# A change to a kernel

A Trainium2 kernel in Tile. Each change is traced through the code before it is run; then its result is given, and at the end why.

## The inputs

From the reference program:

~~~python
D_MODEL = 1024
BATCH = 1
SEQ = 512
DEPTH = 1
D_RNN = 1344
RNN_BLOCKS = 16
RNN_BLOCK_W = D_RNN // RNN_BLOCKS
RNN_CONV_W = 4
LRU_C = 8.0
N_HEADS = 16
N_KV = 4
HEAD_DIM = 64
GROUP = N_HEADS // N_KV
CMP_LEN = 32
CMP_STRIDE = 16
CMP_HIDDEN = 128
SEL_LEN = 64
N_SELECT = 16
WINDOW = 512
Q_BLOCK = 64
D_FF = 3 * D_MODEL
FFN_CONV_W = 3
EPS = 1e-6
NEG = -1e30
FORCE = 1e6
kernel_name = 'hybrid_rglru_nsa_convffn'
_drawn_inputs = setup_inputs
def setup_inputs(seed: int = 0) -> dict:
    key = jax.random.key(seed)
    k = jax.random.split(key, 28)
    def nrm(kk, shape, scale):
        return jax.random.normal(kk, shape, jnp.float32) * scale
    d, hd = D_MODEL, HEAD_DIM
    n_in = 2 * D_RNN + N_HEADS * hd + 6 * N_KV * hd + 3 * N_HEADS + 2 * d
    u = jax.random.uniform(k[9], (D_RNN,), jnp.float32, 0.9, 0.999)
    sg = u ** (1.0 / LRU_C)
    lam = jnp.log(sg) - jnp.log1p(-sg)
    return {
        'x': nrm(k[0], (BATCH, SEQ, d), 1.0),
        'norm1_g': 1.0 + nrm(k[1], (d,), 0.02),
        'w_in': nrm(k[2], (d, n_in), d ** -0.5),
        'rnn_conv_w': nrm(k[3], (RNN_CONV_W, D_RNN), RNN_CONV_W ** -0.5),
        'rnn_conv_b': nrm(k[4], (D_RNN,), 0.02),
        'rg_w_a': nrm(k[5], (RNN_BLOCKS, RNN_BLOCK_W, RNN_BLOCK_W), RNN_BLOCK_W ** -0.5),
        'rg_b_a': nrm(k[6], (D_RNN,), 0.02),
        'rg_w_x': nrm(k[7], (RNN_BLOCKS, RNN_BLOCK_W, RNN_BLOCK_W), RNN_BLOCK_W ** -0.5),
        'rg_b_x': nrm(k[8], (D_RNN,), 0.02),
        'lru_lambda': lam,
        'w_rnn_out': nrm(k[10], (D_RNN, d), D_RNN ** -0.5),
        'q_norm_g': 1.0 + nrm(k[11], (hd,), 0.02),
        'k_cmp_norm_g': 1.0 + nrm(k[12], (hd,), 0.02),
        'k_slc_norm_g': 1.0 + nrm(k[13], (hd,), 0.02),
        'k_win_norm_g': 1.0 + nrm(k[14], (hd,), 0.02),
        'cmp_pe_k': nrm(k[15], (CMP_LEN, hd), 0.1),
        'cmp_w1_k': nrm(k[16], (CMP_LEN * hd, CMP_HIDDEN), (CMP_LEN * hd) ** -0.5),
        'cmp_w2_k': nrm(k[17], (CMP_HIDDEN, hd), CMP_HIDDEN ** -0.5),
        'cmp_pe_v': nrm(k[18], (CMP_LEN, hd), 0.1),
        'cmp_w1_v': nrm(k[19], (CMP_LEN * hd, CMP_HIDDEN), (CMP_LEN * hd) ** -0.5),
        'cmp_w2_v': nrm(k[20], (CMP_HIDDEN, hd), CMP_HIDDEN ** -0.5),
        'w_attn_out': nrm(k[21], (N_HEADS * hd, d), (N_HEADS * hd) ** -0.5),
        'w_out': nrm(k[22], (d, d), d ** -0.5),
        'norm2_g': 1.0 + nrm(k[23], (d,), 0.02),
        'w_up': nrm(k[24], (d, 2 * D_FF), d ** -0.5),
        'ffn_conv_w': nrm(k[25], (FFN_CONV_W, 2 * D_FF), FFN_CONV_W ** -0.5),
        'ffn_conv_b': nrm(k[26], (2 * D_FF,), 0.02),
        'w_down': nrm(k[27], (D_FF, d), D_FF ** -0.5),
    }
def setup_inputs(seed=0):
    import zlib
    import numpy as np
    out = dict(_drawn_inputs(seed))
    spreads = {}
    factors = {'norm1_g': 6.662,
     'rg_b_a': 24.75,
     'rg_b_x': 8.0,
     'q_norm_g': 8.0,
     'k_cmp_norm_g': 50.155,
     'k_slc_norm_g': 8.0,
     'k_win_norm_g': 8.0,
     'cmp_pe_k': 8.0,
     'cmp_pe_v': 27.536,
     'norm2_g': 15.532,
     'ffn_conv_b': 15.375,
     'rnn_conv_b': 3.635}
    for name, (base, spread) in spreads.items():
        noise = np.random.default_rng([zlib.crc32(name.encode()), seed]).standard_normal(out[name].shape)
        drawn = base * np.exp(spread * noise) if base else spread * noise
        out[name] = jnp.asarray(drawn.astype(out[name].dtype))
    for name, factor in factors.items():
        out[name] = (out[name] * factor).astype(out[name].dtype)
    return out
~~~

## The kernel

This version passes the check below. Parts that the changes do not touch are left out, as marked.

~~~python
from contextlib import ExitStack, nullcontext
import numpy as np
import concourse.bass as bass
import concourse.tile as tile
from concourse import mybir
F32 = mybir.dt.float32
F32R = mybir.dt.float32r
I32 = mybir.dt.int32
AF = mybir.ActivationFunctionType
ALU = mybir.AluOpType
AX = mybir.AxisListType
PSUM = bass.MemoryType.PSUM
S = 512
D = 1024
D_RNN = 1344
D_FF = 3072
CH = 126
NCH = 11
NEG = -8e30
EPS = 1e-6
KO = D // 128
FC = D_FF // 128
# ... lines 23 to 26 left out
C_ID, C_ONE, C_MASK, C_CM, C_C01, C_BO, C_RM, C_HL = 0, 128, 256, 768, 896, 1024, 1026, 1030
NC_ = 1032
FILLS = [("q", 2), ("q", 3), ("qn", 1), ("k", 1), ("mga", 0), ("mga", 1), ("q", 4), ("q", 5), ("kf", 2), ("qn", 2),
         ("v", 1), ("mga", 2), ("q", 6), ("mga", 3), ("q", 7), ("qn", 3)]
# ... lines 31 to 42 stand in the diff
NPL = 6
DLAST = 2
SUM_AT, SUM_RATE = 20, ((43, 1.0), (66, 2.4), (82, 16.0), (116, 2.0), (999, 3.0))
WLEAD = 2
EARLY = "mmSSSmmSSmmm"
RNN_STEPS = ("rx0 rx1 rx2 rx3 rg0 rx4 rx5 rg1 scan0 rgate0 rgate1 rg2 rgate2 rgate3 rx6 gelu0 rx7 rgate4 rgate5 rg3 "
             "scan1 rx8 rx9 rgate6 rx10 rgate7 gelu1 rgate8 rg4 rg5 scan2 rgate9 gelu2")
# ... lines 50 to 55 stand in the diff
    p += [("w1v", 0, 1024), ("w1v", 1, 1024), ("q", 1, 1024), ("w2", 0, 192)]
    p += [("v0", 0, 912), ("v0", 1, 912), ("v0", 2, 608)]
    for k, c in FILLS:
        if k == "k":
            p += [("ks", c, 1024), ("kw", c, 1024)]
        elif k == "v":
            p += [("v1", 0, 1024), ("v1", 1, 1024)]
        elif k in ("q", "mga", "mgr"):
            p.append((k, c, 1024))
    p += [("ao", c, 1024) for c in range(8)]
# ... lines 66 to 77 stand in the diff
WIDX = {(n, c): i for i, (n, c, _) in enumerate(PLAN)}
def drain(g):
    while True:
        try:
# ... lines 82 to 86 left out
class Kern:
    def __init__(self, tc, nc, a, out):
        self.tc, self.nc, self.a, self.out = tc, nc, a, out
        self.wpos = 0
        self.wpri = 0
        self.pool_lo = False
# ... lines 93 to 99 stand in the diff
        raw = (rp or self.wp).tile([128, 1024], F32, name="wraw", bufs=1 if one else 2)
        hi = self.wp.tile([128, 1024], F32R, name="whi", bufs=3)
        lo = self.wp.tile([128, 1024], F32R, name="wlo", bufs=3)
        return raw, hi, lo
    def _wprep(self, i, rp=None, pri=None):
        nc = self.nc
        name, c, n = PLAN[i]
        more = self.rp2 if rp is None and i % 2 else None
        if name == "w2":
            raw = self.ea.tile([128, n], F32, name="w2r")
            hi, lo = (self.wp.tile([128, 1024], F32R, name=t, bufs=3) for t in ("whi", "wlo"))
        else:
# ... lines 112 to 118 stand in the diff
                 "u2": ((0, 512, s(0)), (512, 1024, s(1))),
                 "u3": ((0, 512, s(2)), (512, 1024, w[:, 512:1024]))}[name]
        else:
            q = ((0, n, w),)
        for o, e, src in q:
            dma = nc.sync.dma_start(raw[:, o:e], src)
        while self.sum_at <= i:
# ... lines 126 to 128 left out
        with self.tc.high_priority(self.wpri if pri is None else pri):
            self.last_hi = nc.scalar.copy(hi[:, :n], raw[:, :n])
            if self.pool_lo:
                for o in range(0, n, 256):
                    e = slice(o, min(o + 256, n))
                    nc.gpsimd.tensor_sub(lo[:, e], raw[:, e], hi[:, e].bitcast(F32))
            else:
                e = 512 if name == "rob" else n
                nc.vector.tensor_sub(lo[:, :e], raw[:, :e], hi[:, :e].bitcast(F32))
        if name == "rob":
            r = rows(NCH - 1)
            b = lambda x: x[:r, 512:].rearrange("p (m b c) -> p m b c", m=2, b=2)[:, :, 1]
            with self.tc.high_priority(HPRI):
                nc.vector.tensor_sub(b(hi), b(raw), b(hi).bitcast(F32))
        if name == "rg" and n == 1024:
            x = hi[:, 512:]
            with self.tc.high_priority(HPRI):
                nc.scalar.activation(x, x.bitcast(F32), AF.Copy, scale=self.cc[:, C_HL:C_HL + 1])
                nc.vector.scalar_tensor_tensor(x, lo[:, 512:].bitcast(F32), self.cc[:, C_HL + 1:C_HL + 2],
                                               x.bitcast(F32), ALU.mult, ALU.add)
        self.wready[(name, c)] = (hi, lo)
    def w(self, name, c, ahead=1):
        i = WIDX[(name, c)]
        while self.wpos <= min(i + ahead, len(PLAN) - 1):
            self._wprep(self.wpos)
            self.wpos += 1
        return self.wready.pop((name, c))
    def mm3(self, ps, wt, cols, rhs, first, last, rows=128):
        nc = self.nc
        wh, wl = (w[:rows, cols] for w in wt)
        xh, xl = (x[:rows] for x in rhs)
        nc.tensor.matmul(ps, wh, xh, start=first, stop=False)
        nc.tensor.matmul(ps, wh, xl, start=False, stop=False)
        nc.tensor.matmul(ps, wl, xh, start=False, stop=last)
    def proj_g(self, name, c):
        wt = self.w(name, c)
        ps = self.mmps()
        for k in range(KO):
            self.mm3(ps, wt, slice(128 * k, 128 * k + 128), (self.xh[:, k], self.xl[:, k]), k == 0, k == KO - 1)
            yield
        return ps
    def mmps(self):
        if self.early is None:
            return self.ps.tile([128, S], F32, name="mm", bufs=self.mmb)
        tag = EARLY[self.early]
        self.early += 1
        return self.ps.tile([128, S], F32, name="em", tag={"m": "mm", "S": "S"}[tag], bufs={"m": 2, "S": 3}[tag])
    def proj(self, name, c):
        return drain(self.proj_g(name, c))
    def split(self, hi, lo, src):
        self.nc.scalar.copy(hi, src)
        self.nc.vector.tensor_sub(lo, src, hi.bitcast(F32))
    def rsqrt(self, y, m, t):
        v = self.nc.vector
        v.tensor_scalar(y.bitcast(I32), m.bitcast(I32), -0.5, 1597463007.0, op0=ALU.mult, op1=ALU.add)
        v.tensor_mul(t, y, y)
        v.tensor_mul(t, t, m)
        v.scalar_tensor_tensor(t, t, -10.0 / 3, t, ALU.add, ALU.mult)
        v.scalar_tensor_tensor(y, t, 5.0, y, ALU.add, ALU.mult)
        v.tensor_mul(t, y, y)
        v.scalar_tensor_tensor(t, t, -0.5 * (3.0 / 8) ** 3, m, ALU.mult, ALU.mult)
        v.scalar_tensor_tensor(y, t, 1.5 * 3.0 / 8, y, ALU.add, ALU.mult)
    def norm_in(self, k, x, gcol):
        nc = self.nc
        g = self.pp[:, gcol + k:gcol + k + 1]
        nc.scalar.activation(self.xh[:, k], x, AF.Copy, scale=g)
        return nc.vector.scalar_tensor_tensor(self.xl[:, k], x, g, self.xh[:, k].bitcast(F32), ALU.mult, ALU.subtract)
    def norm_sq(self, k, x, pool):
# ... lines 197 to 200 left out
        else:
            sq = pool.tile([128, S], F32, name="sq", bufs=2)
            nc.scalar.activation(sq, x, AF.Square)
            nc.gpsimd.tensor_tensor(self.sqa, self.sqa, sq, ALU.add)
    def build(self):
        tc, nc, a = self.tc, self.nc, self.a
        tp = lambda name, **kw: tc.tile_pool(name=name, bufs=1, reuse_waits="tile", **kw)
        L = ExitStack()
        with L:
# ... lines 210 to 212 left out
            xp = self.xp = L.enter_context(tp("xp"))
            drp = self.drp = L.enter_context(tc.tile_pool(name="drp", bufs=1, space=bass.MemoryType.DRAM))
            self.mg = {}
            for n in ("mga", "mgr"):
                for c in range(8):
                    self.mg[n, c] = drp.tile([128, S], F32, name=f"{n}{c}")
# ... lines 219 to 225 left out
            self.xh = xp.tile([128, KO, S], F32R, name="xh")
            self.xl = xp.tile([128, KO, S], F32R, name="xl")
            R2 = ExitStack()
            with R2:
                with tp("at") as self.at, ExitStack() as at_ps, tc.manual_schedule(engines={mybir.EngineType.PE}):
                    self.ps = at_ps.enter_context(tp("psA", space=PSUM))
                    self.mmb = 2
# ... lines 233 to 239 left out
                    self.ot = otp.tile([128, KO, S], F32, name="ot")
# ... lines 241 to 250 left out
                self.ma = mgp.tile([128, KO, S], F32, name="ma")
                PB = ExitStack()
                self.ps = PB.enter_context(tp("psB", space=PSUM))
                self.mmb = 7
                with tp("xr") as self.xr:
                    self.attn_out()
            with tp("hgp", side="right") as self.hgp:
                self.hgh, self.hgl = {}, {}
                self.wpri = HPRI
                with tp("rnn") as self.rn:
# ... lines 261 to 268 stand in the diff
            with tp("ff") as self.ff, tc.manual_schedule(engines={mybir.EngineType.PE}):
                self.ffn()
            PB.close()
    def run(self, g):
        while True:
# ... lines 274 to 278 left out
    def norm1(self):
        nc, a, at = self.nc, self.a, self.ea
        self.queue = []
        self.gather = False
        self.ms_l = MS_L0
        x = at.tile([128, KO, S], F32, name="x")
# ... lines 285 to 287 left out
        wt = [self.wtiles(), self.wtiles()]
        n = 256
        c = [slice(n * j, n * j + n) for j in range(4)]
        for j in range(4):
            for i in range(2):
                nc.sync.dma_start(wt[i][0][:, c[j]], a["w"][i, :, c[j]])
# ... lines 294 to 298 left out
        for j in range(4):
            for i in range(2):
                k = 2 * j + i
                raw, hi, lo = wt[i]
                self.split(hi[:, c[j]], lo[:, c[j]], raw[:, c[j]])
                xl = self.norm_in(k, x[:, k], P_G1)
                if i == 1:
                    for kk in (k - 1, k):
                        for ps, w in zip(pss, wt):
                            self.mm3(ps, w[1:], slice(128 * kk, 128 * kk + 128), (self.xh[:, kk], self.xl[:, kk]),
                                     kk == 0, kk == KO - 1)
                if k == KO - 1:
# ... lines 311 to 314 left out
        for k in range(KO):
# ... lines 316 to 321 left out
            if k:
                with self.tc.issue_after(xl.ins):
                    nc.vector.tensor_tensor(sqa, sqa, sq, ALU.add)
        self.rstd2t = self.cst.tile([128, 4], F32, name="rstd2t")
        e = at.tile([128, 4, 128], F32, name="rse")
        def token_rstd():
            ms = msp[:, 0:8].rearrange("p (t c) -> p t c", t=4)
            for t in range(4):
                nc.tensor.matmul(ms[:, t], sqa[:, 128 * t:128 * t + 128], self.cc[:, C_ONE:C_ONE + 2],
# ... lines 331 to 333 left out
            with self.tc.high_priority(HPRI):
                nc.vector.tensor_scalar(m, ms[:, :, 0], 1.0 / D, EPS, op0=ALU.mult, op1=ALU.add)
                self.rsqrt(self.rstdt, m, w)
                nc.scalar.copy(e, self.rstdt.rearrange("p (t o) -> p t o", o=1).to_broadcast([128, 4, 128]))
            nc.vector.scalar_tensor_tensor(self.rstd2t, self.rstdt, 1.0 / 64, self.rstdt, ALU.mult, ALU.mult)
        def row_rstd():
# ... lines 340 to 342 left out
            with self.tc.high_priority(HPRI):
                nc.scalar.copy(self.rstd, pt)
        self.later(KO + MS1, token_rstd)
        self.later(KO + RT1, row_rstd)
        for c in range(2):
            pss.append(self.run(self.proj_g("vc", c)))
        return pss
    def before_heads(self, pss):
        nc, at = self.nc, self.at
        self.gkq = self.cst.tile([128, 3], F32, name="gkq")
        nc.vector.tensor_scalar(self.gkq, self.pp[:, P_KS:P_KS + 3], self.pp[:, P_QG:P_QG + 1], None, op0=ALU.mult)
# ... lines 354 to 373 left out
    def later(self, n, f, short=False):
        self.queue.append([n, f, short])
# ... lines 376 to 379 left out
    def due(self, n):
        while self.queue and self.queue[0][0] <= 0 and (n or not self.queue[0][2]):
# ... lines 382 to 385 left out
        return self.ps.tile(shape, F32, name="sp", tag=tag, bufs=n)
    def heads(self):
        fills = self.fills()
        self.ms_l = MS_L
        due = [0.0]
        def fill(n):
            due[0] += n
            while due[0] >= 1:
# ... lines 394 to 410 left out
        for h in range(16):
            nx = self.scores(h + 1) if h < 15 else iter(())
            at = self.attend(h, cur, mid)
            for step, ns in enumerate(STEPS):
# ... lines 415 to 420 left out
                for _ in range(ns):
                    next(nx, None)
                fill(FILL_RATE + FILL_MORE.get((h, step), 0))
            if h < 15:
                cur = drain(nx)
# ... lines 426 to 428 left out
    def fills(self):
        nc = self.nc
        for kind, c in FILLS:
            if kind == "q":
                yield from self.q_proj(c)
            elif kind == "qn":
                self.later(QN_L, lambda c=c: self.q_norm(c))
            elif kind == "k":
                yield from self.k_pair(c)
            elif kind == "kf":
                self.later(1, lambda c=c: self.k_fin(c, 0))
                self.later(4, lambda c=c: self.k_fin(c, 1))
            elif kind == "v":
                yield from self.v_pair(c)
            else:
                ps = yield from self.proj_g(kind, c)
                g = self.mgo.tile([128, S], F32, name="mgo", bufs=2)
                if kind == "mga":
                    nc.scalar.copy(g, ps)
# ... lines 448 to 451 left out
        nc, at = self.nc, self.ea
# ... lines 453 to 469 left out
        nc, at = self.nc, self.ea
        ch = getattr(self, "ch" + kind)
        ps = self.mmps()[:, 0:272].rearrange("p (s g i) -> p s g i", s=2, g=4)
# ... lines 473 to 500 left out
    def compress_out(self):
        nc, at, keep = self.nc, self.ea, self.at
        w2h, w2l = self.w("w2", 0)
        hk, (hv, hvl) = self.hk, self.hv
        ps = self.mmps()[:, 0:256].rearrange("p (g d) -> p g d", g=4)
# ... lines 506 to 514 left out
        ps = self.mmps()[:, 0:128]
# ... lines 516 to 523 left out
        def rest():
            ms = self.ps.tile([128, 128], F32, name="T", bufs=2)
            nc.tensor.matmul(ms, self.cc[:, C_ONE:C_ONE + 128], k2, start=True, stop=True)
            nc.vector.tensor_scalar(k2, ms, 1.0 / 128, EPS, op0=ALU.mult, op1=ALU.add)
            self.rsqrt(y, k2, t)
            nc.vector.scalar_tensor_tensor(kc, kc, self.gkq[:, 2:3], y, ALU.mult, ALU.mult)
            kv = kc.rearrange("p (g i) -> p g i", g=4)
            self.split(self.kcs[:, :, 0], self.kcs[:, :, 1], kv)
        self.later(2, rest)
    def head_ms(self, ps, dst):
        nc, at = self.nc, self.at
# ... lines 535 to 537 left out
        def rest():
            ms = self.short_ps([128, 4, 2])
            for t in range(4):
                nc.tensor.matmul(ms[:, t], sq[:, 128 * t:128 * t + 128], self.cc[:, C_BO:C_BO + 2], start=True, stop=True)
            nc.vector.tensor_copy(dst, ms)
        self.later(self.ms_l, rest, True)
    def head_rms(self, dst, msb, n, post):
        nc, at = self.nc, self.at
# ... lines 546 to 553 left out
        nc, at = self.nc, self.at
# ... lines 555 to 583 left out
        nc, at = self.nc, self.at
# ... lines 585 to 596 left out
        nc, at = self.nc, self.at
        ps = yield from self.proj_g("q", c)
# ... lines 599 to 613 left out
        nc, at = self.nc, self.at
# ... lines 615 to 646 left out
        nc, at = self.nc, self.at
# ... lines 648 to 650 left out
            ps = self.ps.tile([128, n], F32, name="mm", bufs=self.mmb)
# ... lines 652 to 661 left out
    def cmp_scores(self, g):
        nc, at = self.nc, self.at
        s = self.hd.tile([128, 4, 4, 32], F32, name="cs", bufs=1)
        lo = self.hd.tile([128, 4, 4, 32], F32, name="cl", bufs=1)
        for r2 in range(2):
            ps = self.ps.tile([128, 2, 4, 64], F32, name="S", bufs=3)
# ... lines 668 to 697 left out
    def cmp_probs(self, g):
        nc, at = self.nc, self.at
        p = self.cp
        T = self.ps.tile([128, S], F32, name="T", bufs=2)
# ... lines 702 to 715 left out
        nc, at = self.nc, self.at
# ... lines 717 to 729 left out
            ps = self.ps.tile([128, len(xs), n], F32, name="S", bufs=3)
# ... lines 731 to 749 left out
    def attend(self, h, s, mid):
        nc, at = self.nc, self.at
# ... lines 752 to 761 left out
        for bank in ([(0, 0)], [(0, 1), (0, 3)], [(1, 1), (1, 3)], [(1, 0)], [(0, 2), (1, 2)]):
            T = self.ps.tile([128, S], F32, name="T", bufs=2)
# ... lines 764 to 791 left out
        o = slice(64 * (h % 2), 64 * (h % 2) + 64)
        t = at.tile([128, S], F32, name="olo", tag="scr", bufs=2)
        nc.scalar.copy(t[0:64], O[64:128])
        nc.vector.tensor_tensor(self.ot[o, h // 2], O[0:64], t[0:64], ALU.add)
    def out_split(self, otl):
        self.oh = otl.tile([128, KO, S], F32R, name="oh")
        self.ol = otl.tile([128, KO, S], F32R, name="ol")
        for k in range(KO):
            self.split(self.oh[:, k], self.ol[:, k], self.ot[:, k])
    def renorm(self, k):
        nc = self.nc
        x = self.xr.tile([128, S], F32, name="xr", bufs=2)
# ... lines 804 to 806 left out
    def attn_out(self):
        nc, oh, ol = self.nc, self.oh, self.ol
        self.last_tab = self.last_exp
        for k in range(KO):
            nc.sync.dma_start(self.ma[:, k], self.mg["mga", k])
            nc.vector.tensor_mul(self.ma[:, k], self.ma[:, k], self.rstd)
            self.tab(self.ma[:, k], self.ma[:, k], AF.Sigmoid)
        for m in range(8):
            wt = self.w("ao", m)
            ps = self.ps.tile([128, S], F32, name="mm", bufs=self.mmb)
            for k in range(KO):
                self.mm3(ps, wt, slice(128 * k, 128 * k + 128), (oh[:, k], ol[:, k]), k == 0, k == KO - 1)
# ... lines 819 to 821 left out
            ins = nc.vector.tensor_mul(self.ma[:, m], ps, self.ma[:, m]).ins
            if m == 3:
                with self.tc.issue_after(ins):
                    self.c8 = self.lru_c8()
                    self.npw = self.cst.tile([128, 3 * FC + 8], F32, name="npw")
                    for j in range(3):
                        o = P_FW + (2 * j + 1) * FC
                        nc.vector.tensor_scalar(self.npw[:, j * FC:j * FC + FC], self.pp[:, o:o + FC], -1.0, None,
                                                op0=ALU.mult)
# ... lines 831 to 833 left out
    def lru_exp(self):
# ... lines 835 to 837 left out
        self.nc.vector.tensor_scalar(self.lt, lam, -1.0, None, op0=ALU.mult)
        self.nc.vector.tensor_tensor(self.lt, self.lt, lam, ALU.max)
        self.tab(self.ly, self.lt, AF.Exp, scale=-1.0)
    def lru_c8(self):
# ... lines 842 to 847 left out
        v.tensor_scalar(t, y, 2.0, None, op0=ALU.add)
# ... lines 849 to 851 left out
        v.tensor_scalar(y, t, 2.0 / 19, 2.0 / 17, op0=ALU.mult, op1=ALU.add)
        for n in range(15, 0, -2):
            v.tensor_mul(y, y, t)
            v.tensor_scalar(y, y, 2.0 / n, None, op0=ALU.add)
# ... lines 856 to 858 left out
        v.tensor_scalar(c8, t, 8.0, None, op0=ALU.mult)
        return c8
    def rnn(self):
# ... lines 862 to 866 left out
        def rx(c):
# ... lines 868 to 870 left out
            nc.scalar.copy(u[:, 3:], ps)
# ... lines 872 to 875 left out
            for j in range(3):
                nc.vector.scalar_tensor_tensor(xc, u[:, j:j + S], pc(P_CW, j * NCH + c), xc, ALU.mult, ALU.add)
            xch = rn.tile([128, S], F32R, name="xch", bufs=5)
            xcl = rn.tile([128, S], F32R, name="xcl", bufs=5)
            self.split(xch, xcl, xc)
            if (c ^ 1) < NCH:
                st[c ^ 1] = rn.tile([128, S], F32R, name="st", bufs=4)
                i = slice(0, 42) if c % 2 else slice(84, 126)
# ... lines 884 to 886 left out
        def gates(t, xs):
            wt = self.w("rg", t)
# ... lines 889 to 891 left out
            for o in range(n)[::-1]:
                for gi in range(2):
                    pss[o, gi] = self.ps.tile([128, S], F32, name="mm", bufs=self.mmb)
                    b = gi * n + o
                    self.mm3(pss[o, gi], wt, slice(128 * b, 128 * b + 128), xs[o][1:], True, n == 1, rows(2 * t + o))
            for o in range(n)[::-1]:
                c = 2 * t + o
                if n == 2:
                    for gi in range(2):
                        b = gi * n + o
                        nc.tensor.matmul(pss[o, gi], wt[0][0:126, 512 + 128 * b:640 + 128 * b], st[c][0:126],
# ... lines 903 to 908 left out
                res.append((c, r, iv))
            return res
        def scan(batch):
            av = {}
            for c, r, iv in batch:
# ... lines 914 to 918 left out
                nc.vector.scalar_tensor_tensor(r, tm, 1.0, r, ALU.add, ALU.mult)
            for c, r, iv in batch:
                self.tab(r, r, AF.Sqrt, scale=-1.0)
                nc.vector.tensor_mul(iv, iv, r)
                nc.vector.tensor_tensor_scan(iv, av[c], iv, 0.0, ALU.mult, ALU.add)
                hc[c] = iv
        def rgate(c):
            ps = self.proj("rgate", c)
            gs[c] = self.hgp.tile([128, S], F32, name="g", tag=f"l{c}")
            if c < 8:
                self.last_g = nc.scalar.copy(gs[c], ps)
            else:
                with self.tc.high_priority(HPRI):
# ... lines 932 to 934 left out
        def gelu(cs):
            for c in cs:
# ... lines 937 to 942 left out
                self.split(self.hgh[c][:n], self.hgl[c][:n], hg[:n])
                if c == NCH - 1:
                    self.hgb = self.hgp.tile([128, S], F32R, name="hgb")
                    nc.scalar.copy(self.hgb[:n], hg[:n])
# ... lines 947 to 949 left out
        for step in RNN_STEPS:
# ... lines 951 to 953 left out
            elif kind == "rg":
                hs[n] = gates(n, [xs[c] for c in range(2 * n, min(2 * n + 2, NCH))])
            elif kind == "scan":
                scan(sum((hs[t] for t in range(2 * n, 2 * n + 2)), []))
            elif kind == "rgate":
                rgate(n)
            else:
                gelu(range(4 * n, min(4 * n + 4, NCH)))
# ... lines 962 to 973 stand in the diff
            part(m, w, range(8))
        for step in MERGE:
            kind, m = step[:-1], int(step[-1])
            if kind == "roa":
                early(m)
            elif kind == "rob":
                wh, wl = self.w("rob", m)
            elif kind == "a":
                o = 256 * (m % 2)
                part(m, (wh[:, o:], wl[:, o:]), range(8, NCH - 1))
            else:
                for b, x in enumerate((self.hgh[NCH - 1], self.hgb)):
# ... lines 986 to 1010 stand in the diff
            nc.tensor.matmul(ms[:, t], self.sqa[:, 128 * t:128 * t + 128], self.cc[:, C_ONE:C_ONE + 2],
                             start=True, stop=True)
        small = lambda n: mr.tile([128, 4], F32, name=n)
        m, y, w = small("rsm"), small("rsy"), small("rsw")
        e = mr.tile([128, 4, 128], F32, name="rse")
        with self.tc.high_priority(HPRI):
            nc.vector.tensor_scalar(m, ms[:, :, 0], 1.0 / D, EPS, op0=ALU.mult, op1=ALU.add)
            self.rsqrt(y, m, w)
            nc.scalar.copy(e, y.rearrange("p (t o) -> p t o", o=1).to_broadcast([128, 4, 128]))
        ps.append(self.proj("up", FC))
        with self.tc.high_priority(HPRI):
            pt = self.ps.tile([128, S], F32, name="mm", bufs=self.mmb)
            for t in range(4):
                nc.tensor.transpose(pt[:, 128 * t:128 * t + 128], e[:, t], self.ident)
# ... lines 1025 to 1030 stand in the diff
        def first(j, h):
            if h == 0:
                self.ws[j] = self.drp.tile([128, 2048], F32, name=f"ws{j}")
            o = slice(64 * h, 64 * h + 64)
# ... lines 1035 to 1041 stand in the diff
                    first(js[n], h)
                    yield
            if 0 <= n - 1 < len(js):
                add(js[n - 1], slice(0, 64), a["wa"][js[n - 1]])
            if 0 <= n - 2 < len(js):
# ... lines 1047 to 1053 stand in the diff
        pc = lambda base, c: self.pp[:, base + c:base + c + 1]
        nu = 2 * FC
        f = [ff.tile([128, 8, S], F32, name="f0")]
        fs = lambda j: f[j // 8][:, j % 8]
        npw = self.npw
        def conv(src, c, neg=False):
            tap = lambda j: npw[:, j * FC + c - FC:j * FC + c - FC + 1] if neg else pc(P_FW, j * nu + c)
            y = ff.tile([128, S], F32, name="y", bufs=4)
            nc.scalar.activation(y, src, AF.Identity, bias=pc(P_FB, c), scale=tap(2))
            for j in (1, 0):
                n = 2 - j
                nc.vector.scalar_tensor_tensor(y[:, n:], src[:, 0:S - n], tap(j), y[:, n:], ALU.mult, ALU.add)
            return y
        def plain(c):
            ps = self.up0.pop(0) if self.up0 else self.proj("up", c)
            nc.vector.tensor_mul(ps, ps, self.rstd)
# ... lines 1070 to 1076 stand in the diff
            self.split(*SB[name], src)
        def prep(x, tmp):
            for k in range(KO):
                nc.vector.scalar_tensor_tensor(x[:, k], self.xn[:, k], pc(P_G2, k), self.rstd, ALU.mult, ALU.mult)
                if k % 4 == 3:
                    yield
            lo, hi = slice(0, 256), slice(256, 512)
            b11, b12, b21, b22 = x[:, 0:4, lo], x[:, 0:4, hi], x[:, 4:8, lo], x[:, 4:8, hi]
            t = lambda: tmp.tile([128, 4, 256], F32, name="t", bufs=3)
            op("b11", b11)
            t1 = t()
            nc.vector.tensor_sub(t1, b11, b12)
            yield
            op("t1", t1)
            t2 = t()
            nc.vector.scalar_tensor_tensor(t2, t1, -1.0, b22, ALU.mult, ALU.subtract)
            yield
            op("t2", t2)
            t3 = t()
            nc.vector.tensor_sub(t3, b22, b12)
            yield
            op("t3", t3)
            op("b22", b22)
            yield
            op("b21", b21)
            t4 = t()
            nc.vector.scalar_tensor_tensor(t4, t2, -1.0, b21, ALU.mult, ALU.subtract)
# ... lines 1104 to 1141 stand in the diff
        with self.tc.tile_pool(name="xt", bufs=1, reuse_waits="tile") as xt:
            x = xt.tile([128, KO, S], F32, name="xs")
            steps = prep(x, xt)
            for j in range(NPL):
# ... lines 1146 to 1148 left out
                gated(j, yg, plain(FC + j))
                next(steps, None)
            for _ in steps:
                pass
        f += [self.xp.tile([128, 8, S], F32, name="f" + t, tag=t) for t in ("xh", "xl")]
# ... lines 1154 to 1162 stand in the diff
    def down(self, fd, fs):
        nc = self.nc
        ps = [self.ps.tile([128, S], F32, name="mm", bufs=self.mmb) for _ in range(7)]
        ps.append(self.ps.tile([128, S], F32, name="misc"))
        ops = {}
        def get(k):
            w = self.w("dn", k, 2 if k < 2 else 1)
            h, l = (fd.tile([128, S], F32R, name=n, bufs=4) for n in ("fh", "fl"))
            nc.scalar.copy(h, fs(k))
            with self.tc.issue_after(self.last_sum.ins):
                nc.vector.tensor_sub(l, fs(k), h.bitcast(F32))
            ops[k] = (w, (h, l))
        def mm(m, k):
            w, x = ops[k]
            self.mm3(ps[m], w, slice(128 * m, 128 * m + 128), x, k == 0, k == FC - 1)
        get(0)
        get(1)
        for ms in (range(0, 4), range(4, 8)):
            for k in range(2):
                for m in ms:
                    mm(m, k)
        for k in range(2, FC - DLAST):
            get(k)
            for m in range(8):
                mm(m, k)
        for k in range(FC - DLAST, FC):
            get(k)
        for m in range(8):
            for k in range(FC - DLAST, FC):
                mm(m, k)
            o = self.ff.tile([128, S], F32, name="y", bufs=4)
            nc.vector.tensor_add(o, ps[m], self.xn[:, m])
            nc.sync.dma_start(self.out[:, m], o)
def lay_out(i):
    f = np.float32
    w_in = np.asarray(i["w_in"])
    sizes = [D_RNN, D_RNN, 1024] + [256] * 6 + [48, 1024, 1024]
    names = ["rx", "rgate", "q", "kc", "vc", "ks", "vs", "kw", "vw", "ng", "mgr", "mga"]
    wi, o = {}, 0
    for n, s in zip(names, sizes):
        wi[n] = w_in[:, o:o + s]
        o += s
    def kmaj(w):
        return w.reshape(-1, 128, w.shape[1]).transpose(1, 0, 2)
    chans = [slice(CH * c, min(CH * c + CH, D_RNN)) for c in range(NCH)]
    ro = np.zeros((128, NCH, 1024), f)
    for c, s in enumerate(chans):
        ro[:s.stop - s.start, c] = i["w_rnn_out"][s]
    def gate_block(w, co, ci):
        z = np.zeros((128, 128), f)
        for n in range(16):
            a0, a1 = max(84 * n, chans[ci].start), min(84 * n + 84, chans[ci].stop)
            b0, b1 = max(84 * n, chans[co].start), min(84 * n + 84, chans[co].stop)
            if a0 < a1 and b0 < b1:
                z[a0 - chans[ci].start:a1 - chans[ci].start, b0 - chans[co].start:b1 - chans[co].start] = \
                    w[n, a0 - 84 * n:a1 - 84 * n, b0 - 84 * n:b1 - 84 * n]
# ... lines 1219 to 1224 stand in the diff
            w = wi[n][:, chans[c]]
            if n == "rx":
                more = wi["rgate"][:, 1260:1304] if c == NCH - 1 else wi["rgate"][:, 1304 + 2 * c:1306 + 2 * c]
            else:
                more = wi["rgate"][:, 1324 + 2 * c:1326 + 2 * c]
            b = kmaj(np.concatenate([w, more], 1))
        elif n in ("q", "kc", "vc", "ks", "kw", "mgr", "mga"):
            b = kmaj(wi[n][:, 128 * c:128 * c + 128])
        elif n == "v0":
            v = np.concatenate([wi["vs"][:, :128], wi["vw"][:, :128], wi["ng"]], 1)
            b = kmaj(v)[:, 3 * c:3 * c + 3]
        elif n == "v1":
            v = np.concatenate([wi["vs"][:, 128:], wi["vw"][:, 128:]], 1)
            b = kmaj(v)[:, 4 * c:4 * c + 4]
        elif n in ("w1k", "w1v"):
            b = kmaj(np.asarray(i["cmp_w1_" + n[2]]))[:, 8 * c:8 * c + 8]
        elif n == "w2":
            w2k, w2v = np.asarray(i["cmp_w2_k"]), np.asarray(i["cmp_w2_v"])
            b = np.concatenate([w2k, w2k, w2v], 1)
        elif n == "ao":
            b = kmaj(np.asarray(i["w_attn_out"])[:, 128 * c:128 * c + 128])
        elif n == "rg":
            cs = range(2 * c, min(2 * c + 2, NCH))
            b = [gate_block(np.asarray(i[w]), co, co) for w in ("rg_w_a", "rg_w_x") for co in cs]
            if len(cs) == 2:
                for w in ("rg_w_a", "rg_w_x"):
                    for co in cs:
                        z = gate_block(np.asarray(i[w]), co, co ^ 1)
                        k = slice(84, 126) if co % 2 else slice(0, 42)
# ... lines 1254 to 1286 stand in the diff
    pp[:, P_G1:P_G1 + 8] = np.asarray(i["norm1_g"]).reshape(8, 128).T
    pp[:, P_G2:P_G2 + 8] = np.asarray(i["norm2_g"]).reshape(8, 128).T
    for col, n in ((P_KS, "k_slc_norm_g"), (P_KW, "k_win_norm_g"), (P_KC, "k_cmp_norm_g"), (P_QG, "q_norm_g")):
        pp[:, col] = np.tile(np.asarray(i[n]), 2)
    for c, s in enumerate(chans):
# ... lines 1292 to 1298 left out
    nu = 2 * FC
    for j in range(3):
        pp[:, P_FW + j * nu:P_FW + (j + 1) * nu] = np.asarray(i["ffn_conv_w"])[j].reshape(nu, 128).T
    pp[:, P_FB:P_FB + nu] = np.asarray(i["ffn_conv_b"]).reshape(nu, 128).T
    cc = np.zeros((128, NC_), f)
# ... lines 1304 to 1310 left out
    cc[:, C_CM:C_CM + 128] = np.where(ok, 0.0, NEG).reshape(128, 128)
    cc[:, C_C01:C_C01 + 128] = ok.reshape(128, 128)
# ... lines 1313 to 1317 left out
    def pe_pad(pe):
        p = np.asarray(pe).reshape(2, 8, 2, 64).transpose(2, 3, 1, 0).reshape(128, 1, 8, 2)
        z = np.zeros((128, 4, 8, 3), f)
        z[..., :2] = p
# ... lines 1322 to 1328 stand in the diff
    from concourse.bass_utils import run_bass_kernel_spmd
    nc = bacc.Bacc("TRN2", target_bir_lowering=False, num_devices=1)
    arrays = lay_out(inputs)
    aps = {k: nc.dram_tensor("in_" + k, v.shape, mybir.dt.from_np(v.dtype), kind="ExternalInput").ap()
           for k, v in arrays.items()}
    out = nc.dram_tensor("out_0", (128, KO, S), F32, kind="ExternalOutput").ap()
# ... lines 1335 to 1337 left out
    y = np.asarray(r.results[0]["out_0"])
    return np.ascontiguousarray(y.transpose(1, 0, 2).reshape(D, S).T)[None]
~~~

## The check

Each version is built for the chip and then run in the instruction-level simulator with its race detector on. The run must end, and the outputs must be finite and agree with the reference within bounds. A version can fail by a data race, a semaphore race, a deadlock, NaN or inf, wrong values, a read of memory that it has not written, or a refusal by the build. The simulator fills memory that was never written with NaN and refuses most reads of bytes that still belong to an earlier tile. Tile gives a tile its slot at its first write; tiles of one tag take their slots in the order in which the code first writes them, while other ready work may be reordered; a deadlock over slots is found when the kernel is built.

## Change 1, to the kernel above

~~~diff
--- before.py
+++ after.py
@@ -31,12 +31,12 @@
 FILLS += [("mga", 4), ("kf", 3)] + [("mga", c) for c in range(5, 8)] + [("mgr", c) for c in range(8)]
 FILL_RATE = 1.8
 PRO = 5
-FILL_MORE = {(0, 0): 2, (0, 1): 1.5, (1, 5): 0.8, (4, 0): 0.8, (4, 1): 1.5, (4, 2): 1.2, (4, 3): 0.5, (7, 3): 1, (8, 0): 2, (12, 1): 2}
+FILL_MORE = {(0, 0): 2, (0, 1): 1.5, (1, 5): 0.8, (4, 0): 0.8, (4, 1): 1.5, (4, 2): 1.2, (4, 3): 0.5, (7, 3): 1, (8, 0): 2, (12, 1): 2, (14, 5): 1, (15, 0): 1}
 FILL_CP = 1.2
 LAG = 2
 STEPS = (1, 1, 2, 2, 0, 0)
 CMP_AT, CSTEP = 3, 4
-MS_L0, MS_L, KL1, KL2, QN_L = 4, 3, 12, 14, 6
+MS_L0, MS_L, KL1, KL2, QN_L = 4, 3, 14, 16, 6
 MS1, RT1, SQ_W = 2, 8, 4
 VP0 = 4
 HPRI = 200
@@ -50,6 +50,7 @@
 RNN_STEPS = [(s.rstrip("0123456789"), int(s.lstrip("abcdefghijklmnopqrstuvwxyz"))) for s in RNN_STEPS.split()]
 MERGE = ("roa0 roa1 roa2 rob0 a0 a1 roa3 b0 b1 roa4 rob1 a2 b2 roa5 a3 b3 roa6 rob2 a4 b4 a5 b5 roa7 rob3 "
          "a6 b6 a7 b7").split()
+MP = [4 * (m % 2) + m // 2 for m in range(8)]
 def weight_plan():
     p = [("kc", 0, 1024), ("kc", 1, 1024), ("vc", 0, 1024), ("vc", 1, 1024)]
     p += [("ks", 0, 1024), ("kw", 0, 1024), ("w1k", 0, 1024), ("w1k", 1, 1024), ("q", 0, 1024)]
@@ -66,12 +67,15 @@
     p += [(k, c, 256 if (k, c) == ("rg", 5) else 1024) for k, c in RNN_STEPS if k not in ("scan", "gelu")]
     for step in MERGE:
         p += [(step[:3], int(step[3:]), 1024)] if step[:2] == "ro" else []
-    p += [("wo", c, 1024) for c in range(8)]
+    def pairs(a, b):
+        q = [("u1", a, 1024), ("u2", a, 1024)]
+        for j in range(a, b):
+            q += [("u1", j + 1, 1024), ("u2", j + 1, 1024)] * (j + 1 < b) + [("u3", j, 1024), ("u4", j, 512)]
+        return q
+    p += pairs(FC, FC + 4)
     for j in range(NPL):
         p += [("up", j, 1024), ("up", FC + j, 1024)]
-    p += [("u1", NPL, 1024), ("u2", NPL, 1024)]
-    for j in range(NPL, FC):
-        p += [("u1", j + 1, 1024), ("u2", j + 1, 1024)] * (j + 1 < FC) + [("u3", j, 1024), ("u4", j, 512)]
+    p += pairs(NPL, FC)
     p += [("dn", c, 1024) for c in range(24)]
     return p
 PLAN = weight_plan()
@@ -93,7 +97,7 @@
         self.wready = {}
         self.sum_steps = self.sums()
         self.sum_at = SUM_AT
-        self.sum_done = NPL - 1
+        self.sum_done = set()
         self.rp2 = None
     def wtiles(self, rp=None, one=True):
         one = one and rp is not None
@@ -112,7 +116,7 @@
             raw, hi, lo = self.wtiles(rp or more, more is None)
         w = self.a["w"][i, :, :n]
         if name in ("u1", "u2", "u3"):
-            while self.sum_done < c:
+            while c not in self.sum_done:
                 next(self.sum_steps)
             s = lambda n: self.ws[c][32 * n:32 * n + 32].rearrange("r (p x) -> (r p) x", p=4)
             q = {"u1": ((0, 512, w[:, 0:512]), (512, 1024, s(3))),
@@ -261,8 +265,6 @@
                     self.rnn()
                 self.wpri = 0
                 with tp("mrg") as self.mr:
-                    self.mh = self.mr.tile([128, KO, S], F32R, name="mh")
-                    self.ml = self.mr.tile([128, KO, S], F32R, name="ml")
                     self.merge()
                     self.xn = mgp.tile([128, KO, S], F32, name="xn", tag="ma")
                     self.w_out()
@@ -962,12 +964,44 @@
     def merge(self):
         nc, mr = self.nc, self.mr
         sg, ps = {}, {}
+        mr.tile([128, 8], F32, name="mpad")
+        SB = self.SB = {}
+        for n, (t, h) in enumerate([(t, h) for t in ("b11", "t1", "t2", "t3", "b22", "b21", "t4") for h in "hl"]):
+            if n < 6:
+                if n % 3 == 0:
+                    tag = "xh" if n == 0 else "xl"
+                    room = self.xp.tile([128, KO * S], F32R, name="m" + tag, tag=tag)
+                o = 8 + 1024 * (n % 3)
+                x = room[:, o:o + 1024].rearrange("p (k t) -> p k t", k=4)
+            else:
+                x = mr.tile([128, 4, 256], F32R, name="m" + t + h)
+            SB.setdefault(t, []).append(x)
+        def op(name, k, src):
+            h, l = SB[name]
+            self.split(h[:, k], l[:, k], src)
+        def prep(k, x1, x2):
+            lo, hi = slice(0, 256), slice(256, 512)
+            v = nc.vector
+            if x2 is None:
+                op("b11", k, x1[:, lo])
+                v.tensor_sub(x1[:, lo], x1[:, lo], x1[:, hi])
+                op("t1", k, x1[:, lo])
+                return
+            t2 = mr.tile([128, 256], F32, name="mt", bufs=2)
+            v.scalar_tensor_tensor(t2, x1[:, lo], -1.0, x2[:, hi], ALU.mult, ALU.subtract)
+            op("t2", k, t2)
+            v.tensor_sub(x1[:, hi], x2[:, hi], x1[:, hi])
+            op("t3", k, x1[:, hi])
+            op("b22", k, x2[:, hi])
+            op("b21", k, x2[:, lo])
+            v.scalar_tensor_tensor(t2, t2, -1.0, x2[:, lo], ALU.mult, ALU.subtract)
+            op("t4", k, t2)
         def part(m, w, cs):
             for i, c in enumerate(cs):
                 self.mm3(ps[m], w, slice(128 * i, 128 * i + 128), (self.hgh[c], self.hgl[c]), c == 0, False, CH)
         def early(m):
             sg[m] = mr.tile([128, S], F32, name="sg", bufs=5)
-            nc.sync.dma_start(sg[m], self.mg["mgr", m])
+            nc.sync.dma_start(sg[m], self.mg["mgr", MP[m]])
             w = self.w("roa", m)
             self.tab(sg[m], sg[m], AF.Sigmoid)
             ps[m] = self.ps.tile([128, S], F32, name="mm", bufs=self.mmb)
@@ -986,25 +1020,29 @@
                     i = 512 + 256 * (m % 2) + 128 * b
                     nc.tensor.matmul(ps[m], wh[:CH, i:i + 128], x[:CH], start=False, stop=(b == 1))
                 nc.vector.tensor_mul(sg[m], ps[m], sg[m])
-                nc.vector.tensor_add(sg[m], sg[m], self.ma[:, m])
-                self.split(self.mh[:, m], self.ml[:, m], sg[m])
+                nc.vector.tensor_add(sg[m], sg[m], self.ma[:, MP[m]])
+                prep(m // 2, sg[m - m % 2], sg[m] if m % 2 else None)
     def w_out(self):
         nc, mr = self.nc, self.mr
-        for m in range(8):
-            wt = self.w("wo", m)
-            ps = self.ps.tile([128, S], F32, name="mm", bufs=self.mmb)
-            for k in range(KO):
-                self.mm3(ps, wt, slice(128 * k, 128 * k + 128), (self.mh[:, k], self.ml[:, k]), k == 0, k == KO - 1)
-            xr = mr.tile([128, S], F32, name="xr", bufs=2)
-            nc.sync.dma_start(xr, self.a["x"][:, m])
-            nc.vector.tensor_add(self.xn[:, m], ps, xr)
+        man = self.tc.manual_schedule(engines={mybir.EngineType.PE})
+        man.__enter__()
+        def rest(j, r0, r1):
+            self.rest(j, r0, r1)
+            for m, r, f in ((2 * (j - FC), r0, nc.vector.tensor_add), (2 * (j - FC) + 1, r1, nc.vector.tensor_sub)):
+                xr = mr.tile([128, S], F32, name="xr", bufs=2)
+                nc.sync.dma_start(xr, self.a["x"][:, m])
+                f(self.xn[:, m], xr, r)
+        with self.tc.tile_pool(name="sd", bufs=1, reuse_waits="tile") as self.sd:
+            part = self.seed(FC, 3)
+            for j in range(FC, FC + 4):
+                nx = self.seed(j + 1) if j + 1 < FC + 4 else None
+                rest(j, *part)
+                part = nx
         for m in range(8):
             self.norm_in(m, self.xn[:, m], P_G2)
         for m in range(8):
             self.norm_sq(m, self.xn[:, m], mr)
         self.wpri = HPRI
-        man = self.tc.manual_schedule(engines={mybir.EngineType.PE})
-        man.__enter__()
         ps = [self.proj("up", 0)]
         ms = self.ps.tile([128, S], F32, name="misc")[:, 0:8].rearrange("p (t c) -> p t c", t=4)
         for t in range(4):
@@ -1025,6 +1063,47 @@
             nc.scalar.copy(self.rstd, pt)
         man.__exit__(None, None, None)
         self.up0 = ps
+    def prod(self, ps, w, o, name, start=False, ks=range(4)):
+        nc = self.nc
+        for k in ks:
+            c = slice(o + 128 * k, o + 128 * k + 128)
+            xh, xl = (x[:, k] for x in self.SB[name])
+            nc.tensor.matmul(ps, w[0][:, c], xh, start=start and k == 0, stop=False, skip_group_check=True)
+            nc.tensor.matmul(ps, w[0][:, c], xl, start=False, stop=False, skip_group_check=True)
+            nc.tensor.matmul(ps, w[1][:, c], xh, start=False, stop=(k == 3), skip_group_check=True)
+    def seed(self, j, late=4):
+        nc = self.nc
+        r0 = self.ps.tile([128, S], F32, name="mm", bufs=self.mmb)
+        r1 = self.ps.tile([128, S], F32, name="mm", bufs=self.mmb)
+        a, d, c, e = r0[:, 0:256], r0[:, 256:512], r1[:, 0:256], r1[:, 256:512]
+        w = self.w("u1", j, WLEAD)
+        self.prod(a, w, 0, "b11", True)
+        if late == 4:
+            self.prod(c, w, 512, "t2", True)
+            w = self.w("u2", j, WLEAD)
+            self.prod(d, w, 512, "t1")
+            self.prod(e, w, 0, "t3")
+        else:
+            w2 = self.w("u2", j, WLEAD)
+            self.prod(d, w2, 512, "t1")
+            for ks in (range(late), range(late, 4)):
+                self.prod(c, w, 512, "t2", True, ks)
+                self.prod(e, w2, 0, "t3", False, ks)
+        with self.tc.high_priority(HPRI):
+            ad = self.sd.tile([128, S], F32, name="ad", bufs=2)
+            ac = self.sd.tile([128, 256], F32, name="ac", bufs=2)
+            nc.scalar.copy(ad, r0)
+            nc.vector.tensor_tensor(ac, c, ad[:, 0:256], ALU.add)
+            nc.vector.tensor_tensor(d, d, ac, ALU.add)
+            nc.vector.tensor_tensor(c, e, ac, ALU.add)
+            self.last_sum = nc.vector.tensor_tensor(e, c, ad[:, 256:512], ALU.add)
+        return r0, r1
+    def rest(self, j, r0, r1):
+        w = self.w("u3", j, WLEAD)
+        self.prod(r0[:, 256:512], w, 0, "b22")
+        self.prod(r0[:, 0:256], w, 512, "b21")
+        w = self.w("u4", j, WLEAD)
+        self.prod(r1[:, 0:256], w, 0, "t4")
     def sums(self):
         nc, a = self.nc, self.a
         self.ws = {}
@@ -1035,7 +1114,7 @@
             nc.sync.dma_start(self.ws[j][o], a["wi"][j, o])
         def add(j, o, src):
             nc.gpsimd.dma_start(self.ws[j][o], src, accum_op=ALU.add, max_dma_last_dim=8192)
-        js = list(range(NPL, FC))
+        js = [*range(FC, FC + 4), *range(NPL, FC)]
         for n in range(len(js) + 3):
             for h in range(2):
                 if n < len(js):
@@ -1047,7 +1126,7 @@
                 add(js[n - 2], slice(96, 128), self.ws[js[n - 2]][32:64])
             if 0 <= n - 3 < len(js):
                 add(js[n - 3], slice(64, 96), self.ws[js[n - 3]][96:128])
-                self.sum_done = js[n - 3]
+                self.sum_done.add(js[n - 3])
             yield
     def ffn(self):
         nc, ff = self.nc, self.ff
@@ -1070,7 +1149,8 @@
             return conv(ps, c)
         def gated(j, yg, yv):
             nc.gpsimd.tensor_mul(fs(j), yg, yv)
-        SB = {}
+        SB = self.SB = {}
+        self.sd = ff
         ff.tile([128, 8], F32, name="opad")
         def op(name, src):
             SB[name] = [ff.tile([128, 4, 256], F32R, name=name + h) for h in ("h", "l")]
@@ -1104,38 +1184,8 @@
             yield
             op("t4", t4)
             yield
-        def prod(ps, w, o, name, start=False):
-            for k in range(4):
-                c = slice(o + 128 * k, o + 128 * k + 128)
-                xh, xl = (x[:, k] for x in SB[name])
-                nc.tensor.matmul(ps, w[0][:, c], xh, start=start and k == 0, stop=False, skip_group_check=True)
-                nc.tensor.matmul(ps, w[0][:, c], xl, start=False, stop=False, skip_group_check=True)
-                nc.tensor.matmul(ps, w[1][:, c], xh, start=False, stop=(k == 3), skip_group_check=True)
-        def seed(j):
-            r0 = self.ps.tile([128, S], F32, name="mm", bufs=self.mmb)
-            r1 = self.ps.tile([128, S], F32, name="mm", bufs=self.mmb)
-            a, d, c, e = r0[:, 0:256], r0[:, 256:512], r1[:, 0:256], r1[:, 256:512]
-            w = self.w("u1", j, WLEAD)
-            prod(a, w, 0, "b11", True)
-            prod(c, w, 512, "t2", True)
-            w = self.w("u2", j, WLEAD)
-            prod(d, w, 512, "t1")
-            prod(e, w, 0, "t3")
-            with self.tc.high_priority(HPRI):
-                ad = ff.tile([128, S], F32, name="ad", bufs=2)
-                ac = ff.tile([128, 256], F32, name="ac", bufs=2)
-                nc.scalar.copy(ad, r0)
-                nc.vector.tensor_tensor(ac, c, ad[:, 0:256], ALU.add)
-                nc.vector.tensor_tensor(d, d, ac, ALU.add)
-                nc.vector.tensor_tensor(c, e, ac, ALU.add)
-                self.last_sum = nc.vector.tensor_tensor(e, c, ad[:, 256:512], ALU.add)
-            return r0, r1
         def rest(j, r0, r1):
-            w = self.w("u3", j, WLEAD)
-            prod(r0[:, 256:512], w, 0, "b22")
-            prod(r0[:, 0:256], w, 512, "b21")
-            w = self.w("u4", j, WLEAD)
-            prod(r1[:, 0:256], w, 0, "t4")
+            self.rest(j, r0, r1)
             yg = conv(r0, j)
             nc.scalar.activation(yg, yg, AF.Gelu_apprx_tanh)
             gated(j, yg, conv(r1, FC + j, True))
@@ -1154,9 +1204,9 @@
         ff.tile([128, 56], F32, name="fpad")
         with self.tc.tile_pool(name="fd", bufs=1, reuse_waits="tile") as fd:
             self.rp2 = fd
-            part = seed(NPL)
+            part = self.seed(NPL)
             for j in range(NPL, FC):
-                nx = seed(j + 1) if j + 1 < FC else None
+                nx = self.seed(j + 1) if j + 1 < FC else None
                 rest(j, *part)
                 part = nx
             self.down(fd, fs)
@@ -1219,6 +1269,11 @@
         return z
     def up(c):
         return kmaj(np.asarray(i["w_up"])[:, 128 * c:128 * c + 128])
+    def rows2(j):
+        if j < FC:
+            return up(j), up(FC + j)
+        o = 256 * (j - FC)
+        return [kmaj(np.asarray(i["w_out"])[:, x:x + 128]) for x in (o, o + 128)]
     W = np.zeros((len(PLAN), 128, 1024), f)
     for t, (n, c, cols) in enumerate(PLAN):
         if n in ("rx", "rgate"):
@@ -1254,33 +1309,32 @@
                         b.append(np.concatenate([z[k], z[k], z[k], np.zeros((2, 128), f)]))
             b = np.stack(b, 1)
         elif n == "roa":
-            b = ro[:, :8, 128 * c:128 * c + 128]
+            b = ro[:, :8, 128 * MP[c]:128 * MP[c] + 128]
         elif n == "rob":
-            b = [ro[:, k, 128 * m:128 * m + 128] for m in (2 * c, 2 * c + 1) for k in (8, 9)]
-            for m in (2 * c, 2 * c + 1):
+            ms = MP[2 * c:2 * c + 2]
+            b = [ro[:, k, 128 * m:128 * m + 128] for m in ms for k in (8, 9)]
+            for m in ms:
                 r = ro[:84, 10, 128 * m:128 * m + 128]
                 z = np.zeros((2, 128), f)
                 b += [np.concatenate([r, r[h:h + 42], z]) for h in (0, 42)]
             b = np.stack(b, 1)
-        elif n == "wo":
-            b = kmaj(np.asarray(i["w_out"])[:, 128 * c:128 * c + 128])
         elif n == "up":
             b = up(c)
         elif n == "u1":
-            b = np.concatenate([up(c)[:, 0:4], np.zeros((128, 4, 128), f)], 1)
+            b = np.concatenate([rows2(c)[0][:, 0:4], np.zeros((128, 4, 128), f)], 1)
         elif n == "u2":
             continue
         elif n == "u3":
-            b = np.concatenate([np.zeros((128, 4, 128), f), up(c)[:, 4:8]], 1)
+            b = np.concatenate([np.zeros((128, 4, 128), f), rows2(c)[0][:, 4:8]], 1)
         elif n == "u4":
-            b = up(FC + c)[:, 4:8]
+            b = rows2(c)[1][:, 4:8]
         else:
             b = np.asarray(i["w_down"])[128 * c:128 * c + 128]
         W[t, :, :cols] = b.reshape(128, cols)
-    w0 = np.zeros((FC, 4, 128, 4, 128), f)
-    wa = np.zeros((FC, 2, 128, 4, 128), f)
-    for j in range(NPL, FC):
-        g, v = up(j), up(FC + j)
+    w0 = np.zeros((FC + 4, 4, 128, 4, 128), f)
+    wa = np.zeros((FC + 4, 2, 128, 4, 128), f)
+    for j in range(NPL, FC + 4):
+        g, v = rows2(j)
         w0[j] = np.stack([g[:, 0:4], v[:, 0:4], g[:, 4:8], g[:, 0:4]])
         wa[j] = np.stack([v[:, 0:4], v[:, 4:8]])
     pp = np.zeros((128, NP_), f)
@@ -1322,7 +1376,7 @@
         return z
     x = np.asarray(i["x"])[0].T.reshape(8, 128, S).transpose(1, 0, 2)
     arrays = {"w": W, "pp": pp, "cc": cc, "pek": pe_pad(i["cmp_pe_k"]), "pev": pe_pad(i["cmp_pe_v"]),
-              "x": x, "wi": w0.reshape(FC, 128, 2048), "wa": wa.reshape(FC, 64, 2048)}
+              "x": x, "wi": w0.reshape(FC + 4, 128, 2048), "wa": wa.reshape(FC + 4, 64, 2048)}
     return {k: np.ascontiguousarray(v) for k, v in arrays.items()}
 def kernel(**inputs):
     import concourse.bacc as bacc
~~~

### Trace

1. The diff in order, without judgement.
   - FILL_MORE gains (14, 5) and (15, 0). KL1/KL2 go from 12/14 to 14/16.
   - `MP` is a new block permutation. PLAN drops "wo" and gains `pairs(FC, FC + 4)`.
   - `sum_done` becomes a set, and `_wprep` spins until `c` is in it.
   - `build` loses the mrg tiles `mh` and `ml`.
   - `merge` gains `mpad`, two rooms from pool `xp` under tags "xh" and "xl", eight `mr` tiles, and `mt` (bufs 2). It permutes blocks by `MP` and calls `prep` after each `b` step.
   - `w_out` becomes four seed/rest pairs with a pool `sd`.
   - `prod`, `seed` and `rest` become methods; `seed` gains `late`.
   - `sums` covers j = 24..27 first. `ffn` uses the methods and sets `self.sd = ff`.
   - `lay_out` gains `rows2`; `wi` and `wa` have FC + 4 entries.

2. Schedule constants. Two more fill credits and later lags move when queued work is issued. The bodies of `due` and `fill` are left out, so nothing is concluded from them.

3. Does `MP` hold together? It evaluates to [0, 4, 1, 5, 2, 6, 3, 7]. For m = 0 and 1 the blocks are 0 and 4. "roa" takes columns `128 * MP[c]`, the gate load takes `self.mg["mgr", MP[m]]`, and the addend is `self.ma[:, MP[m]]`. "rob" 0 packs `MP[0:2]` = [0, 4], and the kernel reads offset `256 * (m % 2)`. The last pair, m = 6 and 7, gives 3 and 7. All four places agree.

4. Is the algebra of `prep` that of the FFN version? At even m, b11 is the low half of block k, then x1's low half becomes b11 − b12 and is split as t1. At odd m, t2 = −t1 − b22, t3 = b22 − b12, and t4 = −t2 − b21. These are the formulas that the FFN `prep` prints. x1's high half is overwritten only after its last use as b12, in the same instruction. The values match.

5. Are the `sg` slots (bufs=5) enough now that sg[m−1] lives until `b m`? The fifth tile is sg4 at roa4. roa5 reuses sg0, whose last use is in b1, written earlier in MERGE. roa7 takes the slot of sg2, last used in b3, also earlier. No cycle arises there.

6. Do the weights arrive under the right names? PLAN runs u1 24, u2 24, u1 25, u2 25, u3 24, u4 24, and so on. `seed(24, 3)` asks u1 24 and u2 24, then `seed(25)`, then `rest(24)`: the same order. `js` begins with 24..27, so `self.sum_done.add(24)` comes within the fourth trip of `sums`. `w0` and `wa` are filled for 6..27, which covers the DMA indices.

7. Is PSUM accumulation in `seed(24, 3)` sound? In r1's bank, c (t2) at k = 0 has start=True and clears the bank's bits. e (t3) then starts with start=False on disjoint columns and overwrites. For ks = range(3, 4), `start and k == 0` is false, so the second run does not clear e's partial sum. The Trainium skill's PSUM page allows one start per bank and quadrant with disjoint columns. In r0, a starts before d. PE is also under manual schedule, which keeps the written order.

8. Signs: `rest` adds r0 to x and subtracts r1. The FFN use negates r1's taps (`conv(r1, FC + j, True)`), so r1 carries minus the product, and `tensor_sub` of xr and r restores it. Each VectorE add has one PSUM input.

9. Space in mrg: mh and ml were 2 × 16 KiB. The eight `mr` operand tiles are 8 × 4 KiB = 32 KiB, equal. `mt` adds 2 KiB, `mpad` 32 B, and `sd` 2 × 2 + 2 × 1 = 6 KiB. The other pools' sizes are partly left out, so the total cannot be formed.

10. The rooms. `room = self.xp.tile([128, KO * S], F32R, name="m" + tag, tag=tag)`: each is 16 KiB, the size of `self.xh` and `self.xl`. Slices reach 8 + 3 × 1024 = 3080 of 4096 elements, within bounds. Pool `xp` is made with `tp`, so bufs=1: tag "xh" has one slot. That slot is held by `self.xh = xp.tile([128, KO, S], F32R, name="xh")` from `build`.

11. When is the old `self.xh` free? A tile is released after all of its accessors. In `rnn`, `rgate` reaches `proj_g`, which reads `self.xh[:, k]`; those reads come before `merge`. Are there later ones? `w_out` still runs `self.norm_in(m, self.xn[:, m], P_G2)`, whose printed body writes `self.xh[:, k]` and `self.xl[:, k]`. Then `self.proj("up", 0)` and `self.proj("up", FC)` read them, and so does `plain` in `ffn`.

12. Does anything rebind `self.xh` to a fresh tile between? The hunks for `merge` and `w_out` do not assign `self.xh` or `self.xl`; on their tags they assign only the local `room` and entries of `SB`. The `build` hunk around `self.merge()` makes only `xn`. `norm_in` is printed whole and assigns nothing. Left-out lines are unchanged, and the version before needed no second `xh` tile because it never took the tag in `merge`. So the object that `norm_in` writes is the tile from `build`.

13. Following the first writer. At step b0, `op("b11", 0, ...)` does `scalar.copy` into `room[:, 8:264]`, the first write of "mxh", and needs the single slot of tag "xh". The slot is held until the old `self.xh` has had its last access, in `ffn`. That access needs `norm_in` on `self.xn[:, 0]`, which needs `rest(24)` and `seed(24)`, whose first matmul reads `SB["b11"]`, in that very room. The chain closes on itself. Tag "xl" closes likewise through t1l, t2h and t2l.

14. Could reordering break the cycle? Each link is a data dependency or a slot wait with bufs=1, so no priority or schedule helps. The earlier `f` tiles on the same tags in `ffn` do not show this, since they are taken after the last "up" projection through `self.xh`.

15. Weighing. Permutation, algebra, plan order, PSUM flags and signs close by their lines. Space is unproved. The slot cycle of tags "xh" and "xl" is certain on every schedule and is met while scheduling the build, before any value is computed. The forecast is a deadlock over slots: the b11 copy waits for a tile whose later accesses wait for b11.

Verdict before the run: it deadlocks (chance of passing: 7 in 100).

### Result

The version deadlocked.

~~~text
DeadlockException: Deadlock detected!
Tile sg_6327 (needed by I-6328, InstDMACopy from kernel.py::1004) is waiting for a slot of tag 'sg' (without tag= or offset=, a tile's tag is its name) of pool 'mrg' (bufs=5); all of that tag's slots are held by sg_6088, sg_6122, sg_6156, sg_6209, sg_6270.
Tile mxh_6078 (needed by I-6247, InstTensorCopy from kernel.py::183) is waiting for a slot of tag 'xh' of pool 'xp' (bufs=1); all of that tag's slots are held by xh_92.
Tile xr_6893 (needed by I-6894, InstDMACopy from kernel.py::1033) is waiting for a slot of tag 'xr' (without tag= or offset=, a tile's tag is its name) of pool 'mrg' (bufs=2); all of that tag's slots are held by xr_6762, xr_6765.
Tile whi_6590 (needed by I-6594, InstTensorCopy from kernel.py::134) is waiting for a slot of tag 'whi' (without tag= or offset=, a tile's tag is its name) of pool 'wp' (bufs=3); all of that tag's slots are held by whi_6506, whi_6561, whi_6568.
Tile wraw_6674 (needed by I-6677, InstDMACopy from kernel.py::128) is waiting for a slot of tag 'wraw' (without tag= or offset=, a tile's tag is its name) of pool 'wp' (bufs=2); all of that tag's slots are held by wraw_6589, wraw_6641.
If the tiles on a line above must be live at the same time, raise bufs= for their tag or give some of them another tag.
  line 1389, in kernel: with tile.TileContext(nc) as tc:
~~~

## Trying a fix

Step 13 found this fault. In the message `mxh_6078` waits for the one slot of tag 'xh', held by `xh_92`, the tile from `build`. The printed rebinding is missing: `w_out` needs fresh "xh" and "xl" tiles before `norm_in`, so that both old tiles end with `rgate`.

~~~diff
--- before.py
+++ after.py
@@ -1039,4 +1039,6 @@
                 rest(j, *part)
                 part = nx
+        self.xh = self.xp.tile([128, KO, S], F32R, name="xh")
+        self.xl = self.xp.tile([128, KO, S], F32R, name="xl")
         for m in range(8):
             self.norm_in(m, self.xn[:, m], P_G2)
~~~

Each tag now passes in turn from the `build` tile to the room, the new tile and the `f` tile. The rooms are last read in `seed(27)`, before `norm_in` needs their slots, and the `up` projections read the new tiles. The pool grows by no slot. The `sg`, `xr`, `whi` and `wraw` lines should clear as followers of the same stop. The SBUF total with `sd` open, and values or races never reached before, remain the risk. Chance of passing: 88 in 100.

The patched version passed the check.

The run confirms the cause: the patch cures the fault for the check, though the patched version was not run on a chip. The "xh" and "xl" lines were not tested apart. It keeps the whole change, and each wait that it adds is a slot's own. "The printed rebinding is missing" is loose: no printed line after `build` rebinds `self.xh`. The SBUF total fits, since the build passed. No other place to mend shows.

## Why change 1 failed

Deciding rule, from the message and the code: with bufs=1, a second tile of a tag waits for the first one's last access, so that access may not depend on data in the second tile. Before the change, no printed line gave these tags to a second tile until the `f` tiles in `ffn`, which come after the last "up" projection.

On a chip. The build stops while the instructions are being ordered, so no program exists and nothing reaches a chip.

The trace in hindsight. The deciding steps 10 to 13 hold: one slot per tag, the old tile's later accesses in `norm_in` and `proj`, and the chain from `xn` back to b11. Step 12 rested partly on left-out lines ("Left-out lines are unchanged"); the message supports it by naming the holder of tag 'xh', and the passing run, with only a rebinding added, bears it out. Step 5's count holds: roa5 reuses the slot of sg0, last used in b1, and the `sg` wait fits that, since b1 cannot finish while b11 is blocked. Step 9's open space total is settled by the patched version, which built with the same `mr` tiles and `sd`. Step 2's left-out bodies stay unread, but the patched version passed with the new constants.

To carry over. When a change takes a tile under a tag of a bufs=1 pool, list every later access to the earlier tile of that tag, through whatever name is still bound to it. If any of them depends on data held in the new tile, and the tag has only one slot, the slots deadlock. Rebinding the name to a fresh tile before that access avoids this, where the earlier contents are no longer needed; so does another tag or a further slot, where there is room.
